# A change to a kernel

A Trainium2 kernel in raw Bass. Each change is traced through the code before it is run; then its result is given, and at the end why.

## The inputs

From the reference program:

~~~python
D_MODEL = 1024
BATCH = 1
SEQ = 1024
DEPTH = 1
DEC_BATCH = 8
DEC_SEQ = 4
PAST_LEN = 2048
PAGE_SIZE = 128
HEAD_DIM = 64
MIX_WIDTH = D_MODEL
DIFF_HEADS = MIX_WIDTH // (4 * HEAD_DIM)
DIFF_WIDTH = DIFF_HEADS * 2 * HEAD_DIM
DIL_WIDTH = MIX_WIDTH - DIFF_WIDTH
DIL_HEADS = DIL_WIDTH // HEAD_DIM
DIL_CONFIGS = ((128, 1), (512, 4), (2048, 16))
MAX_WINDOW = max(w for w, _ in DIL_CONFIGS)
PROJ_WIDTH = 3 * DIFF_WIDTH + 3 * DIL_WIDTH
ROPE_THETA = 10000.0
ATTN_SCALE = HEAD_DIM ** -0.5
Q_BLOCK = 128
N_KEYS = 128
N_EXPERTS = N_KEYS * N_KEYS
PEER_HEADS = 8
PEER_QDIM = 256
PEER_TOPK = 16
PEER_BLOCK = 128
NORM_EPS = 1e-6
SUBLN_EPS = 1e-5
NEG_INF = -1e30
kernel_name = "hymba_diffattn_dilated_peer_adaln_step"
_drawn_inputs = setup_inputs
def setup_inputs(seed: int = 0) -> dict:
    key = jax.random.key(seed)
    ks = jax.random.split(key, 24)
    f32 = jnp.float32
    n_pages = PAST_LEN // PAGE_SIZE
    n_used = DEC_BATCH * n_pages
    n_pool = n_used + max(1, n_used // 4)
    win_buf = min(MAX_WINDOW, PAST_LEN)
    def nrm(k, shape, s=1.0):
        return jax.random.normal(k, shape, f32) * s
    page_table = jax.random.permutation(ks[6], n_pool)[:n_used].reshape(DEC_BATCH, n_pages).astype(jnp.int32)
    return {
        "x_prompt": nrm(ks[0], (BATCH, SEQ, D_MODEL)),
        "x_sample": nrm(ks[1], (DEC_BATCH, DEC_SEQ, D_MODEL)),
        "cache_k_diff": nrm(ks[2], (DEPTH, n_pool, PAGE_SIZE, DIFF_HEADS, 2 * HEAD_DIM)),
        "cache_v_diff": nrm(ks[3], (DEPTH, n_pool, PAGE_SIZE, DIFF_HEADS, 2 * HEAD_DIM)),
        "state_k_win": nrm(ks[4], (DEPTH, DEC_BATCH, win_buf, DIL_HEADS, HEAD_DIM)),
        "state_v_win": nrm(ks[5], (DEPTH, DEC_BATCH, win_buf, DIL_HEADS, HEAD_DIM)),
        "page_table": page_table,
        "c_prompt": nrm(ks[7], (BATCH, D_MODEL)),
        "c_sample": nrm(ks[8], (DEC_BATCH, D_MODEL)),
        "ada_w": nrm(ks[9], (DEPTH, D_MODEL, 6 * D_MODEL), D_MODEL ** -0.5),
        "ada_b": nrm(ks[10], (DEPTH, 6 * D_MODEL), 0.01),
        "norm_attn_g": 1.0 + nrm(ks[11], (DEPTH, D_MODEL), 0.01),
        "norm_ffn_g": 1.0 + nrm(ks[12], (DEPTH, D_MODEL), 0.01),
        "w_in": nrm(ks[13], (DEPTH, D_MODEL, PROJ_WIDTH), D_MODEL ** -0.5),
        "w_o": nrm(ks[14], (DEPTH, MIX_WIDTH, D_MODEL), MIX_WIDTH ** -0.5),
        "diff_lambda": nrm(ks[15], (DEPTH, 4, HEAD_DIM), 0.1),
        "diff_subln_g": 1.0 + nrm(ks[16], (DEPTH, 2 * HEAD_DIM), 0.01),
        "peer_wq": nrm(ks[17], (DEPTH, D_MODEL, PEER_HEADS * PEER_QDIM), D_MODEL ** -0.5),
        "peer_keys": nrm(ks[18], (DEPTH, PEER_HEADS, 2, N_KEYS, PEER_QDIM // 2), (PEER_QDIM // 2) ** -0.5),
        "peer_u": nrm(ks[19], (DEPTH, N_EXPERTS, D_MODEL), D_MODEL ** -0.5),
        "peer_v": nrm(ks[20], (DEPTH, N_EXPERTS, D_MODEL), PEER_HEADS ** -0.5),
        "final_norm_g": 1.0 + nrm(ks[21], (D_MODEL,), 0.01),
    }
def setup_inputs(seed=0):
    import zlib
    import numpy as np
    out = dict(_drawn_inputs(seed))
    spreads = {}
    factors = {'ada_b': 3.217,
     'norm_attn_g': 6.442,
     'norm_ffn_g': 23.991,
     'diff_subln_g': 38.915,
     'final_norm_g': 29.862}
    for name, (base, spread) in spreads.items():
        noise = np.random.default_rng([zlib.crc32(name.encode()), seed]).standard_normal(out[name].shape)
        drawn = base * np.exp(spread * noise) if base else spread * noise
        out[name] = __import__('jax').numpy.asarray(drawn.astype(out[name].dtype))
    for name, factor in factors.items():
        out[name] = (out[name] * factor).astype(out[name].dtype)
    return out
~~~

## The kernel

This version passes the check below. Parts that the changes do not touch are left out, as marked.

~~~python
import math
from contextlib import ExitStack
import concourse.bass as bass
import numpy as np
from concourse import mybir
ACT = mybir.ActivationFunctionType
ALU = mybir.AluOpType
AX = mybir.AxisListType
F32 = mybir.dt.float32
F32R = mybir.dt.float32r
U32 = mybir.dt.uint32
I32 = mybir.dt.int32
# ... lines 13 to 16 left out
TP = 1024
# ... lines 18 to 21 left out
GROUP = 512
# ... lines 23 to 33 left out
NK = 128
PH = 8
TOPK = 16
NHC = 2 * PH
SHIFT1, SCALE1, GATE1, SHIFT2, SCALE2, GATE2 = range(6)
ND = 5
# ... lines 40 to 55 left out
def step(eng, steps, instruction):
    instruction.then_inc(steps.sem, 1)
    steps.n += 1
    eng.wait_ge(steps.sem, steps.now())
# ... lines 60 to 93 left out
def project(nc, io, keep):
# ... lines 95 to 107 left out
    with ExitStack() as ctx:
        def sb(name, shape, dt=F32):
            return ctx.enter_context(nc.sbuf_tensor(name, shape, dt))
# ... lines 111 to 198 left out
        with nc.Block() as block:
            @block.sync
            def _(sp):
# ... lines 202 to 251 left out
                sp.dma_start(keep.iota[:], io["t_iota"]).then_inc(small_in, 16)
# ... lines 253 to 563 left out
def prompt_attn(nc, io, keep):
# ... lines 565 to 569 left out
    with ExitStack() as ctx:
        def sb(name, shape, dt=F32):
            return ctx.enter_context(nc.sbuf_tensor(name, shape, dt))
# ... lines 573 to 583 left out
        pS = ctx.enter_context(nc.psum_tensor("a_pS", [P, 2, TP], F32))
# ... lines 585 to 615 left out
        with nc.Block() as block:
# ... lines 617 to 633 left out
            def _(pe):
# ... lines 635 to 645 left out
                def scores(t):
# ... lines 647 to 652 left out
                    for c0 in range(0, w, 512):
                        c1 = min(w, c0 + 512)
                        for s in range(2):
                            rows = slice(HD * s, HD * s + HD)
                            mm = nc.tensor.matmul(pS[:, s, c0:c1], qkT[rows, j % 2, 0, i * P:(i + 1) * P],
# ... lines 658 to 700 left out
            def _(v):
                v.wait_ge(bias_in, 16)
                def maxima(t):
# ... lines 704 to 706 left out
                    for s in range(2):
                        step(v, dve, nc.vector.tensor_tensor_reduce(
                            S[:, e, s, 0:w], pS[:, s, 0:w], bias[:, j // CH, TP - w:TP], SCALE, -3e38,
# ... lines 710 to 791 left out
def sample_attn(nc, io, keep):
# ... lines 793 to 798 left out
    with ExitStack() as ctx:
        def sb(name, shape, dt=F32):
            return ctx.enter_context(nc.sbuf_tensor(name, shape, dt))
# ... lines 802 to 822 left out
        pJ = ctx.enter_context(nc.psum_tensor("s_pJ", [P, 4, 512], F32))
        pR = ctx.enter_context(nc.psum_tensor("s_pR", [P, 4, 512], F32))
        pS = pJ[:, 0:2].rearrange("p j n -> p (j n)")
# ... lines 826 to 855 left out
        with nc.Block() as block:
# ... lines 857 to 879 left out
            def _(pe):
                pe.wait_ge(small_in, 48)
                for t in range(2):
                    for c in range(2 * CH):
                        g, n = c // CH, c % CH
                        col = (3 * g + t) * GROUP + n * P
                        tr = nc.tensor.transpose(pA[:, (t * 2 * CH + c) * TS:(t * 2 * CH + c + 1) * TS],
                                                 new[:, col:col + P], keep.ident[0:TS, 0:TS])
# ... lines 888 to 891 left out
                def unit(b, g):
# ... lines 893 to 895 left out
                    for c in range(CH):
                        for n in range(NB):
                            nc.tensor.matmul(pS[R * n:R * n + R, 0:KEYS], qd[:, g, c * R:(c + 1) * R],
                                             kv[g][:, PB * n:PB * (n + 1), c * P:(c + 1) * P], start=(c == 0),
                                             stop=(c == CH - 1), skip_group_check=True)
                    for c in range(CH):
                        mm = nc.tensor.matmul(pS[R * (NB - 1):P, NEW:NEW + SQ], qd[:, g, c * R:(c + 1) * R],
# ... lines 903 to 908 left out
                    nc.tensor.transpose(pS[0:SQ, TURNED:TURNED + R], S[R * (NB - 1):P, NEW:NEW + SQ],
# ... lines 910 to 942 left out
            def _(v):
                nc.vector.memset(pS[:, 512:], 0.0).then_inc(zeroed, 1)
# ... lines 945 to 955 left out
                def unit(b, g):
                    u = 2 * b + g
                    col = slice(u, u + 1)
                    v.wait_ge(scored, u + 1)
                    step(v, dve, nc.vector.tensor_tensor_reduce(S[:], pS[:, 0:SW], bias[:, g], SCALE, -3e38,
                                                                ALU.add, ALU.max, mx[:, col]))
                    nc.vector.tensor_scalar(nmx[:, col], mx[:, col], -1.0, None, ALU.mult).then_inc(max_done, 1)
# ... lines 963 to 965 left out
                    nc.vector.tensor_copy(ATn[:], pS[0:SQ, TURNED:TURNED + R]).then_inc(probs_out, 1)
# ... lines 967 to 1004 left out
            def _(act):
                for u in range(UNITS):
                    col = slice(u, u + 1)
# ... lines 1008 to 1010 left out
                    nc.scalar.activation(S[:], S[:], ACT.Exp, bias=nmx[:, col], accum_out=sums[:, col]).then_inc(exp_done, 1)
# ... lines 1012 to 1018 left out
def mix_out(nc, io, keep):
# ... lines 1020 to 1026 left out
    with ExitStack() as ctx:
        def sb(name, shape, dt=F32):
            return ctx.enter_context(nc.sbuf_tensor(name, shape, dt))
# ... lines 1030 to 1352 left out
def peer_route(nc, io, keep):
    HALF = P // 2
    GT = 4
    SLOTS = 4
# ... lines 1357 to 1363 left out
    SPOTS, OPEN = 32, 25
    LATE = len(ORDER) - ND
    spread_at = -(-ND // LATE) * NGT
    EXPS = tuple(NHC + 3 + 3 * i for i in range(ND))
    TURNS = (NHC + 5, NHC + 9)
    def rows_before(spot):
        return ND * NGT * spot // (SPOTS * LATE)
    WIDE = (GTK, DT)
    PER_TILE = WIN_SHARES // (ND - 1)
    COPY_EVERY = -(-NGT // PER_TILE)
    assert PER_TILE * (ND - 1) == WIN_SHARES and -(-NGT // COPY_EVERY) == PER_TILE
    with ExitStack() as ctx:
        def sb(name, shape, dt=F32):
            return ctx.enter_context(nc.sbuf_tensor(name, shape, dt))
        room = keep.OT[:].rearrange("p k t -> p (k t)")
        s, rest = (room[:, n * NHC * NK:(n + 1) * NHC * NK].rearrange("p (c n) -> p c n", n=NK) for n in range(2))
        hot1, hot2 = (room[:, n * NHC * NK:(n + 1) * NHC * NK].rearrange("p (s t n) -> p s t n", s=SLOTS, t=GT)
                      for n in range(2, 4))
        top = room[:, 4 * NHC * NK:4 * NHC * NK + NHC * TOPK].rearrange("p (c k) -> p c k", c=NHC)
        at = sb("r_at", [P, NHC, TOPK], U32)
        atf = at[:].bitcast(F32)
        sums = sb("r_sums", [P, PH, TOPK * TOPK])
        best = sb("r_best", [P, PH, TOPK])
        place = sb("r_place", [P, PH, TOPK], U32)
        part = sb("r_part", [P, 4, PH * TOPK], U32)
        partf = part[:].bitcast(F32)
        far = place[:].rearrange("p h k -> p (h k)").bitcast(F32)
        pick_late = sb("r_pick", [P, 3, PH * TOPK])
        den = sb("r_den", [P, PH])
        rden = sb("r_rden", [P, PH])
        off = sb("r_off", [P, 2, 2, NK])
        second = sb("r_second", [P, SLOTS, GT])
        wh = sb("q_wh", [P, 2, KC, P], F32R)
        wl = sb("q_wl", [P, 2, KC, P], F32R)
        pickTs = sb("r_pickT", [P, 2, 4, P])
        G = sb("r_G", [P, 2, NK, HALF])
        spare = G[:].rearrange("p h i t -> p (h i t)")
        wq = spare[:, 0:2 * D].rearrange("p (u k n) -> p u k n", u=2, k=KC)
        keysT = spare[:, 2 * D:2 * D + NHC * NK].rearrange("p (c n) -> p c n", c=NHC)
        at0 = 2 * D + NHC * NK
        qT = spare[:, at0:at0 + 2 * DT].rearrange("p (u t) -> p u t", u=2)
        S = spare[:, at0 + 2 * DT:at0 + 4 * DT].rearrange("p (u i n) -> p u i n", u=2, i=ND)
        left = spare[:, at0 + 4 * DT:at0 + 5 * DT].rearrange("p (i n) -> p i n", i=ND)
        kept = spare[:, NK * HALF:NK * HALF + 2 * ND * NHC * TOPK].rearrange("p (w i n) -> p w i n", w=2, i=ND)
        at1 = NK * HALF + 2 * ND * NHC * TOPK
        picks = spare[:, at1:at1 + ND * 3 * PH * TOPK].rearrange("p (i n k) -> p i n k", i=ND, n=3)
        tops, ats = (kept[:, w].rearrange("p i (c k) -> p i c k", c=NHC) for w in range(2))
        pp = ctx.enter_context(nc.psum_tensor("r_pp", [P, 512], F32))
        pG = ctx.enter_context(nc.psum_tensor("r_pG", [P, SLOTS, GT, NK], F32))
        pS = ctx.enter_context(nc.psum_tensor("q_pS", [P, 3, 4, NK], F32))
        pq = pG[:].rearrange("p s t n -> p s (t n)").rearrange("p (u b) n -> p u b n", u=2)
        wq_in = [nc.alloc_semaphore(f"q_wq_in{u}") for u in range(2)]
        keys_in = nc.alloc_semaphore("q_keys_in")
        hi_done = nc.alloc_semaphore("q_hi_done")
        lo_done = nc.alloc_semaphore("q_lo_done")
        queried = nc.alloc_semaphore("q_queried")
        q_out = nc.alloc_semaphore("q_out")
        scored = nc.alloc_semaphore("q_scored")
        s_out = nc.alloc_semaphore("q_s_out")
        s_stored = [nc.alloc_semaphore(f"q_s_stored{u}") for u in range(2)]
        s_in = nc.alloc_semaphore("r_s_in")
        s_used = nc.alloc_semaphore("r_s_used")
        s_seen = nc.alloc_semaphore("q_s_seen")
        shifted = nc.alloc_semaphore("r_shifted")
        exp_done = nc.alloc_semaphore("r_exp_done")
        picked = nc.alloc_semaphore("r_picked")
        pick_turned = nc.alloc_semaphore("r_pick_turned")
        pick_out = nc.alloc_semaphore("r_pick_out")
        hot1_done = nc.alloc_semaphore("r_hot1_done")
        hot2_done = nc.alloc_semaphore("r_hot2_done")
        off_done = nc.alloc_semaphore("r_off_done")
        last_done = nc.alloc_semaphore("r_last_done")
        spread = nc.alloc_semaphore("r_spread")
        g_out = nc.alloc_semaphore("r_g_out")
        g_stored = keep.g_stored
        sample_done = nc.alloc_semaphore("r_sample_done")
        second_done = nc.alloc_semaphore("r_second_done")
        dve = Steps(nc, "r_dve")
        gview = io["s_g"].rearrange("n j i t -> n j (i t)")
        def stores(x):
# ... lines 1444 to 1449 stand in the diff
        def width(i):
            return P if i < NT else TS
        with nc.Block() as block:
            @block.sync
            def _(sp):
                def weights(x):
                    sp.dma_start(wq[:, x % 2], io["wq_t"][x % NHC]).then_inc(wq_in[x % 2], 16)
                def load(n):
                    i = ORDER[ND + n]
                    if n:
                        sp.wait_ge(s_used, n)
                    sp.dma_start(s[0:width(i)], io["s_s"][i * P:i * P + width(i)]).then_inc(s_in, 16)
                for x in range(2):
                    weights(x)
                sp.dma_start(keysT, io["keys_t"]).then_inc(keys_in, 16)
                for x in range(2 * NHC):
                    c = x % NHC
                    if x + 2 < 2 * NHC:
                        sp.wait_ge(lo_done, x + 1)
                        weights(x + 2)
                    if x >= NHC:
                        sp.wait_ge(s_out, x + 1)
                        sp.dma_start(io["s_s"][DT:TP, c].rearrange("(i p) n -> p i n", p=P), S[:, x % 2, 0:GP]
                                     ).then_inc(s_stored[x % 2], 16)
                        sp.dma_start(io["s_s"][TP:T, c], S[0:TS, x % 2, GP]).then_inc(s_stored[x % 2], 16)
                for u in range(2):
                    sp.wait_ge(s_stored[u], stores(2 * NHC - 2 + u))
                def store(i):
                    for h in range(2):
                        sp.wait_ge(g_out, NGT * i + GROUPS * (h + 1))
                        sp.dma_start(gview[2 * i + h], G[:, h].rearrange("p i t -> p (i t)")).then_inc(g_stored[h], 16)
                load(0)
                for i in range(ND):
                    if i + 1 < LATE:
                        load(i + 1)
                    store(i)
            @block.vector
            def _(v):
                def rows(i, g):
                    pickT = pickTs[:, i % 2]
                    v.wait_ge(pick_out, i + 1)
                    if NGT * i + g >= SLOTS:
# ... lines 1492 to 1498 stand in the diff
                    v.wait_ge(s_out, x + 1)
                    for lo in (0, BEST):
                        for i in range(ND):
                            y = nc.vector.max(tops[:, i, x, lo:lo + BEST], (left if lo else S[:, x % 2])[:, i])
                        step(v, dve, y)
                        for i in range(ND):
                            y = nc.vector.max_index(ats[:, i, x, lo:lo + BEST].bitcast(U32), tops[:, i, x, lo:lo + BEST],
                                                    (left if lo else S[:, x % 2])[:, i])
                            if lo == 0:
                                y = nc.vector.match_replace(left[:, i], tops[:, i, x, 0:BEST], S[:, x % 2, i], -3e38)
                        if lo == 0:
                            y.then_inc(s_seen, 1)
                            v.wait_ge(s_seen, x + 1)
                        else:
                            step(v, dve, y)
                def search(i, between):
                    w, n = width(i), PLACE[i] - ND
                    v.wait_ge(s_in, 16 * n + 16)
                    for lo in (0, BEST):
                        src = s if lo == 0 else rest
                        for c in range(NHC):
                            x = nc.vector.max(top[0:w, c, lo:lo + BEST], src[0:w, c])
                            if c % 4 == 1:
                                between()
                        step(v, dve, x)
                        for c in range(NHC):
                            x = nc.vector.max_index(at[0:w, c, lo:lo + BEST], top[0:w, c, lo:lo + BEST], src[0:w, c])
                            if lo == 0:
                                x = nc.vector.match_replace(rest[0:w, c], top[0:w, c, 0:BEST], s[0:w, c], -3e38)
                            if c % 4 == 1:
                                between()
                        if lo == 0:
                            x.then_inc(s_used, 1)
                            v.wait_ge(s_used, n + 1)
                        else:
                            step(v, dve, x)
                    join(i, top, at, atf, between)
                def join(i, top, at, atf, between):
                    w = width(i)
                    pick = pick_of(i)
                    def two(ap, c):
                        return ap[0:w].rearrange("p (h c) k -> p h c k", c=2)[:, :, c]
                    for a, b, lo, hi in ((slice(0, NEAR), TOPK, 0, NEAR * TOPK), (slice(NEAR, TOPK), FEW, NEAR * TOPK, CAND)):
                        na = a.stop - a.start
                        nc.vector.tensor_tensor(
                            sums[0:w, :, lo:hi].rearrange("p h (a b) -> p h a b", a=na),
                            two(top, 0)[:, :, a].unsqueeze(3).to_broadcast([w, PH, na, b]),
                            two(top, 1)[:, :, 0:b].unsqueeze(2).to_broadcast([w, PH, na, b]), ALU.add)
                    step(v, dve, nc.vector.tensor_copy(atf[0:w], at[0:w]))
                    between()
                    other = rest.rearrange("p c n -> p (c n)").rearrange("p (h n) -> p h n", h=PH)
                    for lo in (0, BEST):
                        src = sums if lo == 0 else other
                        for h in range(PH):
                            x = nc.vector.max(best[0:w, h, lo:lo + BEST], src[0:w, h, 0:CAND])
                            if h % 4 == 1:
                                between()
                        step(v, dve, x)
                        for h in range(PH):
                            x = nc.vector.max_index(place[0:w, h, lo:lo + BEST], best[0:w, h, lo:lo + BEST], src[0:w, h, 0:CAND])
                            if lo == 0:
                                x = nc.vector.match_replace(other[0:w, h, 0:CAND], best[0:w, h, 0:BEST],
                                                            sums[0:w, h, 0:CAND], -3e38)
                            if h % 4 == 1:
                                between()
                        step(v, dve, x)
                    flat = place[0:w].rearrange("p h k -> p (h k)")
                    wgt = pick[0:w, 2].rearrange("p (h k) -> p h k", h=PH)
                    nc.vector.tensor_tensor(wgt, best[0:w], best[0:w, :, 0:1].to_broadcast([w, PH, TOPK]),
                                            ALU.subtract).then_inc(shifted, 1)
                    nc.vector.tensor_scalar(part[0:w, 0], flat, 4, None, ALU.logical_shift_right)
                    nc.vector.tensor_scalar(part[0:w, 1], flat, TOPK - 1, None, ALU.bitwise_and)
                    nc.vector.tensor_scalar(part[0:w, 2], flat, 2, None, ALU.logical_shift_right)
                    step(v, dve, nc.vector.tensor_scalar(part[0:w, 3], flat, FEW - 1, None, ALU.bitwise_and))
                    step(v, dve, nc.vector.tensor_copy(partf[0:w], part[0:w]))
                    between()
                    nc.vector.tensor_scalar(far[0:w], partf[0:w, 0], float(NEAR), None, ALU.is_ge)
                    step(v, dve, nc.vector.tensor_tensor(partf[0:w, 2:4], partf[0:w, 2:4], partf[0:w, 0:2], ALU.subtract))
                    step(v, dve, nc.vector.tensor_tensor(partf[0:w, 2:4], partf[0:w, 2:4],
                                                         far[0:w].unsqueeze(1).to_broadcast([w, 2, PH * TOPK]), ALU.mult))
                    step(v, dve, nc.vector.tensor_tensor(partf[0:w, 0:2], partf[0:w, 0:2], partf[0:w, 2:4], ALU.add))
                    step(v, dve, nc.vector.scalar_tensor_tensor(
                        out=partf[0:w, 0], in0=far[0:w], scalar=float(NEAR - NEAR * TOPK // FEW), in1=partf[0:w, 0],
                        op0=ALU.mult, op1=ALU.add))
                    for c in range(2):
                        eq = (sums if c == 0 else other)[0:w].rearrange("p h (k a) -> p h k a", k=TOPK)
                        step(v, dve, nc.vector.tensor_tensor(
                            eq, keep.iota[0:w, 0:TOPK].unsqueeze(1).unsqueeze(1).to_broadcast([w, PH, TOPK, TOPK]),
                            partf[0:w, c].rearrange("p (h k) -> p h k", h=PH).unsqueeze(3)
                            .to_broadcast([w, PH, TOPK, TOPK]), ALU.is_equal))
                        between()
                        step(v, dve, nc.vector.tensor_tensor(
                            eq, eq, two(atf, c).unsqueeze(2).to_broadcast([w, PH, TOPK, TOPK]), ALU.mult))
                        between()
                        nc.vector.tensor_reduce(pick[0:w, c].rearrange("p (h k) -> p h k", h=PH), eq, AX.X, ALU.add)
                        between()
                def total(i):
                    w, n = width(i), PLACE[i]
                    pick = pick_of(i)
                    wgt = pick[0:w, 2].rearrange("p (h k) -> p h k", h=PH)
                    v.wait_ge(exp_done, n + 1)
                    step(v, dve, nc.vector.tensor_reduce(den[0:w], wgt, AX.X, ALU.add))
                    step(v, dve, nc.vector.reciprocal(rden[0:w], den[0:w]))
                    return wgt, rden[0:w].unsqueeze(2).to_broadcast([w, PH, TOPK])
                def gather_list(i):
                    w, t = width(i), i - ND
                    pick = pick_of(i)
                    wgt, scale = total(i)
                    idx = keep.g_idx[:, t * P:(t + 1) * P] if w == P else keep.s_idx[:]
                    x = nc.vector.scalar_tensor_tensor(out=idx, in0=pick[0:w, 0], scalar=float(NK), in1=pick[0:w, 1],
                                                       op0=ALU.mult, op1=ALU.add)
                    if w == P:
                        step(v, dve, x)
                    else:
                        x.then_inc(sample_done, 1)
                    out = (keep.g_w[:, t * P:(t + 1) * P] if w == P else keep.s_w[:]).rearrange("p (h k) -> p h k", h=PH)
                    x = nc.vector.tensor_tensor(out, wgt, scale, ALU.mult)
                    if w == P:
                        step(v, dve, x)
                    else:
                        x.then_inc(sample_done, 1)
                def weights(i):
                    wgt, scale = total(i)
                    nc.vector.tensor_tensor(wgt, wgt, scale, ALU.mult).then_inc(picked, 1)
                def turn(i):
                    v.wait_ge(pick_turned, i + 1)
                    if i >= 2:
                        v.wait_ge(spread, NGT * (i - 1))
                    pickT = pickTs[:, i % 2]
                    turned = turned_at(i)
                    nc.vector.tensor_copy(pickT[:, 0:3], turned[:, 0:3 * P].rearrange("p (n t) -> p n t", n=3))
                    nc.vector.tensor_scalar(pickT[:, 3], turned[:, 2 * P:3 * P], -1.0, None, ALU.mult).then_inc(pick_out, 1)
                    v.wait_ge(pick_out, i + 1)
                for x in range(NHC):
                    firsts(x)
# ... lines 1634 to 1639 stand in the diff
                    for n in range(made[0], rows_before(spots[0])):
                        if n % NGT == 0:
                            turn(n // NGT)
                        rows(n // NGT, n % NGT)
                    made[0] = rows_before(spots[0])
                for i in ORDER[ND:]:
                    search(i, between)
                    gather_list(i)
                assert spots[0] == SPOTS * LATE and made[0] == ND * NGT
            @block.scalar
            def _(act):
                def scores_away(x):
                    u, dense = x % 2, x < NHC
                    act.wait_ge(scored, x + 1)
                    if 2 <= x < NHC + 2:
                        act.wait_ge(s_seen, x - 1)
                    elif x >= 2:
                        act.wait_ge(s_stored[u], stores(x - 2))
                    if dense:
                        nc.scalar.activation(S[:, u, 0:4], pS[:, u], ACT.Copy)
                        nc.scalar.activation(S[:, u, 4], pS[:, 2, 0], ACT.Copy).then_inc(s_out, 1)
                    else:
                        nc.scalar.activation(S[:, u, 0:GP], pS[:, u, 0:GP], ACT.Copy)
                        nc.scalar.activation(S[0:TS, u, GP], pS[0:TS, u, GP], ACT.Copy).then_inc(s_out, 1)
                def queries_away(x):
                    act.wait_ge(queried, x + 1)
                    if x >= 2:
                        act.wait_ge(scored, x - 1)
                    if x < NHC:
                        nc.scalar.activation(qT[:, x % 2].rearrange("p (b w) -> p b w", b=NBD), pq[:, x % 2, :, 0:WD],
                                             ACT.Copy).then_inc(q_out, 1)
                    else:
                        nc.scalar.activation(qT[:, x % 2, 0:GTK], pq[:, x % 2, 0, 0:GTK], ACT.Copy).then_inc(q_out, 1)
                def exps(i):
                    w, n = width(i), PLACE[i]
                    pick = pick_of(i)
                    act.wait_ge(shifted, n + 1)
                    nc.scalar.activation(pick[0:w, 2], pick[0:w, 2], ACT.Exp).then_inc(exp_done, 1)
                for x in range(2 * NHC):
                    queries_away(x)
                    if x:
                        scores_away(x - 1)
                    if x in EXPS:
                        exps(EXPS.index(x))
                scores_away(2 * NHC - 1)
                for u in range(2):
                    act.wait_ge(s_stored[u], stores(2 * NHC - 2 + u))
                def make(i, g):
                    u, pickT = g % SLOTS, pickTs[:, i % 2]
                    act.wait_ge(pick_out, i + 1)
                    col = slice(GT * g + GT - 1, GT * g + GT)
                    for n in range(2):
                        x = nc.scalar.activation(off[:, n, g % 2], keep.iota[:], ACT.Abs, scale=-1.0, bias=pickT[:, n, col])
                    x.then_inc(off_done, 1)
                    act.wait_ge(off_done, NGT * i + g + 1)
                    if NGT * i + g >= SLOTS:
                        act.wait_ge(spread, NGT * i + g - SLOTS + 1)
                    nc.scalar.activation(hot1[:, u, GT - 1], off[:, 0, g % 2], ACT.Relu, scale=pickT[:, 3, col],
                                         bias=pickT[:, 2, col])
                    nc.scalar.activation(hot2[:, u, GT - 1], off[:, 1, g % 2], ACT.Relu, scale=-1.0,
                                         bias=keep.ones[:, 0:1]).then_inc(last_done, 1)
                def leave(i, g):
                    h, at = g // GROUPS, GT * (g % GROUPS)
                    act.wait_ge(spread, NGT * i + g + 1)
                    if i:
                        act.wait_ge(g_stored[h], 16 * i)
                    elif g == GROUPS:
                        act.wait_ge(pick_turned, ND)
                    nc.scalar.activation(G[:, h, :, at:at + GT], pG[:, g % SLOTS].rearrange("p t i -> p i t"),
                                         ACT.Copy).then_inc(g_out, 1)
                for g in range(SLOTS):
                    make(0, g)
                for i in range(ND):
                    for g in range(NGT):
                        for n in range(LATE):
                            if NGT * i + g == rows_before(SPOTS * n + OPEN):
                                exps(ORDER[ND + n])
                        leave(i, g)
                        ahead = NGT * i + g + SLOTS
                        if ahead < ND * NGT:
# ... lines 1720 to 1728 left out
            def _(pool):
# ... lines 1730 to 1737 left out
                for i in range(ND):
                    pickT = pickTs[:, i % 2]
                    pool.wait_ge(pick_out, i + 1)
                    for q in range(NGT // SLOTS):
                        g0 = SLOTS * q
# ... lines 1743 to 1745 left out
                        nc.gpsimd.tensor_copy(second[:].rearrange("p s t -> p (s t)"),
                                              pickT[:, 1, GT * g0:GT * (g0 + SLOTS)]).then_inc(second_done, 1)
                        pool.wait_ge(second_done, NGT // SLOTS * i + q + 1)
                        for u in range(SLOTS):
                            if done + u >= SLOTS:
                                pool.wait_ge(spread, done + u - SLOTS + 1)
                            for t in range(GT - 1):
                                x = nc.gpsimd.tensor_scalar(hot2[:, u, t], keep.iota[:], second[:, u, t:t + 1], None,
# ... lines 1754 to 1761 left out
            def _(pe):
# ... lines 1763 to 1778 left out
                def scores(x):
# ... lines 1780 to 1785 left out
                    for i in range(ND if x < NHC else GP + 1):
                        w = P if x < NHC or i < GP else TS
                        mm = nc.tensor.matmul(pS[0:w, u if i < 4 else 2, i % 4], qT[:, u, i * P:i * P + w], keysT[:, c],
                                              start=True, stop=True)
                    mm.then_inc(scored, 1)
                def turn(i):
# ... lines 1792 to 1794 left out
                    x.then_inc(pick_turned, 1)
# ... lines 1796 to 1803 left out
                for i in range(ND):
                    for g in range(NGT):
                        u, done = g % SLOTS, NGT * i + g
# ... lines 1807 to 1809 left out
                        if done >= SLOTS:
                            pe.wait_ge(g_out, done - SLOTS + 1)
                        else:
                            pe.wait_ge(q_out, 2 * NHC)
                        for t in range(GT):
                            x = nc.tensor.matmul(pG[:, u, t], hot2[:, u, t], hot1[:, u, t], start=True, stop=True)
                        x.then_inc(spread, 1)
                        if i == 0 and g in (SLOTS, SLOTS + 1):
                            pe.wait_ge(s_out, 2 * NHC)
                            turn(2 + g - SLOTS)
                        if i == 0 and g == 2 * SLOTS:
# ... lines 1821 to 1829 left out
def peer_experts(nc, io, keep):
    with ExitStack() as ctx:
        def sb(name, shape, dt=F32):
            return ctx.enter_context(nc.sbuf_tensor(name, shape, dt))
# ... lines 1834 to 2157 left out
def finish(nc, io, keep):
    with ExitStack() as ctx:
        def sb(name, shape, dt=F32):
            return ctx.enter_context(nc.sbuf_tensor(name, shape, dt))
# ... lines 2162 to 2289 left out
    before = nc.snapshot_sems()
# ... lines 2291 to 2293 left out
def build(nc, io):
    keep = Keep()
    with ExitStack() as ctx:
        def sb(name, shape, dt=F32):
            return ctx.enter_context(nc.sbuf_tensor(name, shape, dt))
        keep.ident = sb("k_ident", [P, P])
        keep.ones = sb("k_ones", [P, P])
        keep.iota = sb("k_iota", [P, NK])
        keep.param = sb("k_param", [P, NMOD + 3 * KC + 1])
        keep.mod = sb("k_mod", [P, NMOD, NCOND])
        keep.gs2 = sb("k_gs2", [P, KC, NCOND])
        keep.neglam = sb("k_neglam", [P, 1])
        keep.halves = sb("k_halves", [P, 2])
        keep.sign = sb("k_sign", [P, 2])
        keep.OT = sb("k_OT", [P, KC, T])
        keep.kv0_in = nc.alloc_semaphore("k_kv0_in")
# ... lines 2310 to 2315 left out
        keep.acc = room[:, 0:KC * DT].rearrange("p (k t) -> p k t", k=KC)
        keep.rest = room[:, KC * DT:KC * T]
        keep.hi_d = sb("k_hi_d", [P, KC, DT], F32R)
        keep.lo_d = sb("k_lo_d", [P, KC, DT], F32R)
        keep.g_idx = sb("k_g_idx", [P, STEPS], I32)
        keep.g_w = sb("k_g_w", [P, STEPS])
        keep.s_idx = sb("k_s_idx", [TS, PH * TOPK], I32)
        keep.s_w = sb("k_s_w", [TS, PH * TOPK])
        keep.g_stored = [nc.alloc_semaphore(f"k_g_stored{n}") for n in range(2)]
        keep.spread_out = nc.alloc_semaphore("k_spread_out")
        keep.idx_out = nc.alloc_semaphore("k_idx_out")
        keep.win_out = nc.alloc_semaphore("k_win_out")
# ... lines 2328 to 2371 left out
~~~

## The check

Each version is built for the chip and then run in the instruction-level simulator with its race detector on. The run must end, and the outputs must be finite and agree with the reference within bounds. A version can fail by a data race, a semaphore race, a deadlock, NaN or inf, wrong values, a read of memory that it has not written, or a refusal by the build. The simulator fills memory that was never written with NaN and refuses most reads of bytes that still belong to an earlier tile.

## Change 1, to the kernel above

~~~diff
--- before.py
+++ after.py
@@ -1444,6 +1444,7 @@
             return 32 * ((x - NHC) // 2 + 1)
         def pick_of(i):
             return picks[:, i] if i < ND else pick_late[:]
+        iota = pS[:, 2, 3]
         def turned_at(i):
             banks = [pp[:]] + [pS[:, n].rearrange("p t n -> p (t n)") for n in (2, 0, 1)]
             return banks[i % len(banks)]
@@ -1492,7 +1493,7 @@
                         v.wait_ge(spread, NGT * i + g - SLOTS + 1)
                     for t in range(GT - 1):
                         col = slice(GT * g + t, GT * g + t + 1)
-                        x = nc.vector.tensor_scalar(hot1[:, g % SLOTS, t], keep.iota[:], pickT[:, 0, col], pickT[:, 2, col],
+                        x = nc.vector.tensor_scalar(hot1[:, g % SLOTS, t], iota, pickT[:, 0, col], pickT[:, 2, col],
                                                     ALU.is_equal, ALU.mult)
                     x.then_inc(hot1_done, 1)
                 def firsts(x):
@@ -1634,6 +1635,8 @@
                 for i in range(ND):
                     join(i, tops[:, i], ats[:, i].bitcast(U32), ats[:, i], lambda: None)
                     weights(i)
+                v.wait_ge(pick_turned, 2)
+                step(v, dve, nc.vector.tensor_copy(iota, keep.iota[:]))
                 made, spots = [0], [0]
                 def between():
                     spots[0] += 1
~~~

### Trace

1. Hunks in order.
 - Hunk 1 adds `iota = pS[:, 2, 3]`, a [128,128] fp32 view of PSUM: bank 2 of `q_pS`, columns 384 to 511.
 - Hunk 2 makes the first operand of the Vector `tensor_scalar` in `rows` this view instead of `keep.iota[:]`. Output `hot1` and the scalars from `pickT` stay.
 - Hunk 3 adds, on Vector after the `join`/`weights` loop, `v.wait_ge(pick_turned, 2)` and a stepped `tensor_copy(iota, keep.iota[:])`, adding one to `dve`.

2. Shape and legality. `pS` is [P, 3, 4, NK]; 4·128·4 = 2048 bytes, so index 1 picks a bank. `pp` has one bank, `pG` four and `pS` three, eight in all, and nothing new is allocated. VectorE may write 4-byte elements to PSUM and take one PSUM tensor input. In `rows` the pointer scalars `pickT[:, 0, col]` and `pickT[:, 2, col]` lie in SBUF (`r_pickT`), so there is a single PSUM input. Both new operands are legal, and an fp32 copy keeps the values 0..127 exact.

3. Who else writes columns 384 to 511 of bank 2? Dense `scores(x)` writes `pS[0:w, u if i < 4 else 2, i % 4]`: with ND = 5, bank 2 gets only i = 4, sub-column 0. For x >= NHC the index i reaches GP; ACT reads `pS[0:TS, u, GP]`, whose size-4 dimension bounds GP by 3, so i < 4 and banks 0 and 1 serve. The view's columns are untouched by scores.

4. Turns: `banks = [pp, pS 2, pS 0, pS 1]`, index i % 4. Trips: i=0 pp, i=1 bank 2, i=2 bank 0, i=3 bank 1, i=4 pp. Vector reads `turned[:, 0:3 * P]`, columns 0 to 383. The transposes themselves are in omitted lines; the printed consumer needs three blocks. Only turn 1 uses bank 2, and the new copy comes after it, so even a wider write would precede the copy.

5. Does another engine touch bank 2 while Vector writes or reads it? The Trainium skill's PSUM page says two engines on one bank and quadrant collide even at disjoint columns, so ordering must cover the bank. PE: turn 1 increments `pick_turned` to 2, attached to `x`, and the tensor engine page has matmuls complete in program order, so `wait_ge(pick_turned, 2)` covers turns 0 and 1. Dense scores precede `s_out` 16, awaited by `firsts(15)`. ACT: the last bank 2 read is `pS[:, 2, 0]` at x = 15, and that very instruction increments `s_out`. Turns 2, 3 and 4 run later but on banks 0, 1 and pp. Thus every foreign bank 2 access shown finishes before the copy.

6. Could the wait for 2 hang? It needs `picked` for tiles 0 and 1, given by `weights(0)` and `weights(1)` before it. The PE grid starts turns at `turn(2 + g - SLOTS)`, hence turns 0 and 1 come earlier; TURNS = (21, 25) suits the query loop. `weights(4)` already waits `exp_done` 5, issued by ACT at x = 31 after `queries_away(31)`, which needs PE past query 31. No printed Vector instruction after the new wait feeds the PE query loop: `wh`/`wl` preparation is not on Vector, whose lines are all printed. The wait is met at about the point where it is issued.

7. Semaphore meaning: `pick_turned` rises only on PE, one per turn in order. Value 2 has one meaning; the later `v.wait_ge(pick_turned, i + 1)` in `turn(0)` and `turn(1)` is already satisfied. `dve` is counted through `steps.now()`, so the extra step shifts later targets consistently.

8. First read. Are any `rows` calls ahead of the copy? `between` is defined below it, and `firsts` does not call `rows`; `join` in the first loop gets `lambda: None`. First call: `turn(0)` then `rows(0, 0)`, after `step` has awaited the copy. A middle read, i = 1: `turn(1)` reads bank 2 columns 0 to 383 on Vector itself, leaving the view intact. Last, i = 4: nothing has overwritten it, since later start=True matmuls clear only bits of their own banks, not data.

9. `keep.iota` still feeds ACT `make` and Pool; an added Vector read of it conflicts with no write in this function. Its load belongs to `project`.

10. Weighing: the riskiest access is Vector's use of bank 2 beside PE turns. It is closed by `v.wait_ge(pick_turned, 2)` together with the bank list, which sends turns 2 to 4 elsewhere. The omitted PE lines leave a small doubt. The forecast is a pass.

Verdict before the run: it passes the check (chance of passing: 90 in 100).

### Result

The version passed the check.

## Why change 1 passed

A near version deadlocked:

~~~text
DeadlockException: Deadlock detected!
simulate(): machine quiescent with 30 timeline(s) still parked — deadlock:
  core 0 I-10434: parked on SemWait { wait: SyncWait { sync_type: semaphore, id: 118, ant_name: Some("r_s_used"), wait_mode: sem_ge_imm, wait_value: Some(1), wait_reg: None }, receive_overhead_ns: 0 }
  core 0 I-11347: parked on SemWait { wait: SyncWait { sync_type: semaphore, id: 123, ant_name: Some("r_pick_turned"), wait_mode: sem_ge_imm, wait_value: Some(4), wait_reg: None }, receive_overhead_ns: 7 }
[cut]
~~~

From that version to this one:

~~~diff
--- before.py
+++ after.py
@@ -1445,5 +1445,5 @@
         def pick_of(i):
             return picks[:, i] if i < ND else pick_late[:]
-        iota = pS[:, 1, 3]
+        iota = pS[:, 2, 3]
         def turned_at(i):
             banks = [pp[:]] + [pS[:, n].rearrange("p t n -> p (t n)") for n in (2, 0, 1)]
@@ -1636,5 +1636,5 @@
                     join(i, tops[:, i], ats[:, i].bitcast(U32), ats[:, i], lambda: None)
                     weights(i)
-                v.wait_ge(pick_turned, ND - 1)
+                v.wait_ge(pick_turned, 2)
                 step(v, dve, nc.vector.tensor_copy(iota, keep.iota[:]))
                 made, spots = [0], [0]
~~~

The place most likely to break is the wait that guards the copy into `iota = pS[:, 2, 3]`. The bank list `[pp[:]] + [... for n in (2, 0, 1)]` gives bank 2 to turn 1 only, so `v.wait_ge(pick_turned, 2)` is enough: PE's turns 0 and 1 are complete. PE can reach both before Vector enters its `between`/`rows` loop, since they follow `weights(0)` and `weights(1)`.

The near version put the view in bank 1, which turn 3 uses, and so waited for `pick_turned` 4. Turns 2 and 3 are `turn(2 + g - SLOTS)`, called at `i == 0 and g in (SLOTS, SLOTS + 1)`, that is g = 4 and 5, inside PE's grid loop. That loop's matmuls, issued ahead of those turns, read `hot1[:, u, t]`, which Vector's `rows` writes after the new wait. Vector waited for PE and PE for Vector's `rows`. The message shows a wait on `r_pick_turned` for 4, matching `ND - 1`; the other parked wait, `r_s_used` for 1, needs `search`, also behind that wait on Vector.

In this version the copy's bank neighbours are finished too: the last dense read of `pS[:, 2, 0]` increments `s_out`, awaited in `firsts`. The rule that decides is the code's own program order per engine; bank-wide separation is from the Trainium skill's PSUM page.

On a chip. No chip run of this version is shown, and a pass in the simulator leaves that open.

The trace in hindsight. The forecast was right. Steps 4 to 6 decide it: bank 2 belongs to turn 1, and the count of 2 is reachable before `rows`. Step 6 says "`weights(4)` already waits `exp_done` 5, issued by ACT at x = 31 after `queries_away(31)`"; recounted, EXPS is 19, 22, 25, 28, 31 and the claim holds. TURNS is 21 and 25, as stated. Step 4 and step 6 lean on left-out PE lines for the transposes and for where turns 0 and 1 are called; the pass settles in the simulator that `pick_turned` reaches 2. The trace did not spell out that turns 2 and 3 depend on `rows`, which is what makes a larger count fatal.

To carry over. When constant data is parked in a PSUM bank that another engine also writes, find that bank's last foreign access and check that the count awaited can be reached without any instruction queued behind the wait.
